# A change to a kernel

A Trainium2 kernel in Tile. Each change is traced through the code before it is run; then its result is given, and at the end why.

## The inputs

From the reference program:

~~~python
D_MODEL = 1024
BATCH = 1
SEQ = 512
DEPTH = 1
DEC_BATCH = 1
DEC_SEQ = 64
PAST_LEN = 512
CHUNK = 64
N_META = 16
RMS_EPS = 1e-6
SSD_HEADS = 16
SSD_HEAD_DIM = 64
SSD_GROUPS = 2
SSD_HPG = SSD_HEADS // SSD_GROUPS
SSD_STATE = 64
SSD_WIDTH = SSD_HEADS * SSD_HEAD_DIM
CONV_W = 4
CONV_DIM = SSD_WIDTH + 2 * SSD_GROUPS * SSD_STATE
S5_WIDTH = D_MODEL // 2
S5_GROUP_CH = 16
S5_GROUPS = S5_WIDTH // S5_GROUP_CH
S5_STATE = 64
SB_HEADS = 8
SB_HEAD_DIM = 64
SB_WIDTH = SB_HEADS * SB_HEAD_DIM
SB_BLOCK = 128
SB_SCALE = 1.0 / math.sqrt(SB_HEAD_DIM)
N_BRANCH = 3
D_FF = 4 * D_MODEL
OFF_Z = 0
OFF_XBC = OFF_Z + SSD_WIDTH
OFF_DT = OFF_XBC + CONV_DIM
OFF_U = OFF_DT + SSD_HEADS
OFF_Q = OFF_U + S5_WIDTH
OFF_K = OFF_Q + SB_WIDTH
OFF_V = OFF_K + SB_WIDTH
OFF_GATE = OFF_V + SB_WIDTH
IN_COLS = OFF_GATE + N_BRANCH * D_MODEL
kernel_name = 'hybrid_ssd_s5_stickbreak_stream_step'
~~~

The reference program's inputs, by name, type and shape:

~~~text
x_prompt: float32 [1, 512, 1024]
x_sample: float32 [1, 64, 1024]
cache_k: float32 [1, 1, 512, 8, 64]
cache_v: float32 [1, 1, 512, 8, 64]
state_conv: float32 [1, 1, 3, 1280]
state_ssd: float32 [1, 1, 2, 8, 64, 64]
state_s5_re: float32 [1, 1, 32, 64]
state_s5_im: float32 [1, 1, 32, 64]
meta_tokens: float32 [16, 1024]
norm_mix: float32 [1, 1024]
w_in: float32 [1, 1024, 7440]
conv_w: float32 [1, 4, 1280]
conv_b: float32 [1, 1280]
dt_bias: float32 [1, 16]
a_log: float32 [1, 16]
d_ssd: float32 [1, 16]
norm_ssd: float32 [1, 1024]
lam_re: float32 [1, 32, 64]
lam_im: float32 [1, 32, 64]
log_step: float32 [1, 32]
b_re: float32 [1, 32, 64, 16]
b_im: float32 [1, 32, 64, 16]
c_re: float32 [1, 32, 16, 64]
c_im: float32 [1, 32, 16, 64]
d_s5: float32 [1, 32, 16]
w_glu: float32 [1, 512, 2048]
q_norm: float32 [1, 64]
k_norm: float32 [1, 64]
w_lift_a: float32 [1, 1024, 1024]
w_lift_c: float32 [1, 512, 1024]
w_out: float32 [1, 1024, 1024]
norm_ffn: float32 [1, 1024]
w_up: float32 [1, 1024, 4096]
w_down: float32 [1, 4096, 1024]
~~~

## The kernel

This version passes the check below. Parts that the changes do not touch are left out, as marked.

~~~python
import math
from contextlib import ExitStack, nullcontext
import concourse.bass as bass
import concourse.tile as tile
from concourse import mybir
F32 = mybir.dt.float32
F32R = mybir.dt.float32r
BF16 = mybir.dt.bfloat16
I32 = mybir.dt.int32
AF = mybir.ActivationFunctionType
OP = mybir.AluOpType
PSUM = bass.MemoryType.PSUM
DRAM = bass.MemoryType.DRAM
TP, TS = 528, 64
T = TP + TS
NM = 16
TA = T - NM
H = T // 2
NB, NBS = TP // 8, TS // 8
NX = NB + 1 + NBS + 1
MB = NM // 8
NY = NX - 1 - MB
XW = 3 + TP + 3 + TS
CW = XW - 3
EPS = 1e-6
PI_A, PI_B, PI_C = 3.140625, 9.67502593994140625e-4, 1.5099579909783765e-7
LN2_A, LN2_B = 0.693359375, -2.12194440e-4
MAGIC = 12582912.0
# ... lines 29 to 34 stand in the diff
def _fields(d, spec):
    o = 0
    for n, w in spec:
        d[n] = (o, w)
        o += w
    return o
NA = _fields(PA, [("norm_mix", 8), ("norm_ffn", 8), ("norm_ssd", 8), ("conv_w", 40), ("conv_b", 10),
                  ("d_ssd", 8), ("q_norm", 1), ("k_norm", 1), ("dt_bias", 16), ("a_log", 16),
# ... lines 43 to 45 left out
CST = {}
NC_ = _fields(CST, [("ident", 128), ("tri", 128), ("blk", 128), ("msk", 128), ("msk_s", 64), ("eye2", 16)])
# ... lines 48 to 59 left out
OUTS = {"y_out": (8, 128, TA), "k_out": (4, 128, T), "v_out": (4, 128, T), "conv_out": (128, 10, 6),
        "ssd_out": (2, 128, 512), "s5_out": (128, 4, 16)}
def pack(x):
    import numpy as np
    f = np.ascontiguousarray
    xc = np.concatenate([x["meta_tokens"], x["x_prompt"][0], x["x_sample"][0]], axis=0)
    out = {"xT": f(xc.T).reshape(8, 128, T)}
# ... lines 67 to 97 left out
    st = lambda v: v.reshape(16, 128).T
    gc = lambda v: v.reshape(16, 128, 16).transpose(1, 0, 2).reshape(128, 256)
    dp = np.zeros((8, 16, 32, 16), w_in.dtype)
# ... lines 101 to 124 left out
def unpack(r):
# ... lines 126 to 132 left out
    s5 = r["s5_out"].transpose(1, 2, 0).reshape(4, 1, 1, 32, 64)
# ... lines 134 to 137 left out
def body(tc, io):
    nc = tc.nc
    V, S, G, PE, SP = nc.vector, nc.scalar, nc.gpsimd, nc.tensor, nc.sync
    def pool(name, bufs, **kw):
        return tc.tile_pool(name=name, bufs=bufs, **kw)
    with ExitStack() as ctx:
        const = ctx.enter_context(pool("const", 1))
        keep = ctx.enter_context(pool("keep", 1))
        wraw = ctx.enter_context(pool("wraw", 3))
        wspl = ctx.enter_context(pool("wspl", SPLITS))
        ev = ctx.enter_context(pool("ev", 2))
        dram = ctx.enter_context(pool("dram", 1, space=DRAM))
        psd = ctx.enter_context(pool("psd", 3, space=PSUM))
        psz = ctx.enter_context(pool("psz", 1, space=PSUM))
        psg = ctx.enter_context(pool("psg", 3, space=PSUM))
        pa = const.tile([128, NA], F32, name="pa")
        SP.dma_start(pa, io["pa"])
        A = lambda n, i=0, w=1: pa[:, PA[n][0] + i:PA[n][0] + i + w]
# ... lines 156 to 158 left out
        C = lambda n: cst[:, CST[n][0]:CST[n][0] + CST[n][1]]
# ... lines 160 to 162 left out
        one, eps = col[:, 0:1], col[:, 1:2]
        ones = const.tile([128, 128], F32, name="ones")
# ... lines 165 to 168 left out
        def tt(e, o, a, b, op):
            e.tensor_tensor(o, a, b, op=op)
# ... lines 171 to 188 left out
        def rstd_of(p, ss, size, out, n, tag):
            l = p.tile([128, 296], F32, name=tag + "l", tag=tag + "l")[:, :n]
            S.activation(l, ss, AF.Ln, scale=1.0 / size, bias=eps)
            S.activation(out, l, AF.Exp, scale=-0.5)
            V.scalar_tensor_tensor(l, ss, size * EPS, out, op0=OP.add, op1=OP.mult)
            tt(V, l, l, out, OP.mult)
            V.scalar_tensor_tensor(out, l, -3.0 * size, out, op0=OP.add, op1=OP.mult)
        def sigmoid(a, out, scale=1.0):
# ... lines 197 to 219 left out
        def load(i):
            if i < len(UNITS) and i not in loaded:
                w = wraw.tile([128, 1024], F32, name="w_raw", tag="w_raw")
                with (urgent() if i > 2 else nullcontext()):
                    SP.dma_start(w, io["wts"][i])
# ... lines 225 to 245 left out
        def mm3(ps, wh, wl, kt, xh, xl, cols, base=0, start=True, stop=True):
            for k in range(kt):
                c = slice((base + k) * 128, (base + k + 1) * 128)
                PE.matmul(ps, wh[:, c], xh[:, k, cols], start=start and k == 0, stop=False)
                PE.matmul(ps, wh[:, c], xl[:, k, cols], start=False, stop=False)
                PE.matmul(ps, wl[:, c], xh[:, k, cols], start=False, stop=stop and k == kt - 1)
        halves = [slice(0, H), slice(H, T)]
# ... lines 253 to 265 stand in the diff
                ahead(i)
            if weave:
                pss = [psd.tile([128, 512], F32, name="ps_d", tag="d") for _ in parts]
                for k in range(kt):
                    for ps, cols in zip(pss, parts):
                        mm3(ps[:, :cols.stop - cols.start], w[0], w[1], 1, xh[:, k:k + 1], xl[:, k:k + 1], cols,
                            base=base + k, start=k == 0, stop=k == kt - 1)
                for ps, cols in zip(pss, parts):
                    evac(cols, ps[:, :cols.stop - cols.start])
                return w
            for cols in parts:
                n = cols.stop - cols.start
                ps = psd.tile([128, 512], F32, name="ps_d", tag="d")
# ... lines 279 to 294 stand in the diff
        n1 = tc.alloc_tile_pool(name="n1", bufs=1)
        hu = n1.tile([128, 8, T], F32R, name="hu")
        hv = n1.tile([128, 8, T], F32R, name="hv")
        xt = n1.tile([128, 8, T], F32, name="xt")
        pb = s5p.tile([128, NBP], F32, name="pb")
        load(0)
        for k in range(8):
            SP.dma_start(xt[:, k, :], io["xT"][k])
        load(1)
        SP.dma_start(pb, io["pb"])
        SP.dma_start(cst, io["cst"])
        prepare(0)
        ps = psz.tile([128, 1024], F32, name="ps_w", tag="z")
        for _ in range(WARM):
            PE.matmul(ps[:, 0:128], ones, ones, start=True, stop=True)
        sqs = []
        rstd = n1.tile([128, T], F32, name="rstd")
        for k in range(8):
            x, g = xt[:, k, :], gm[:, k:k + 1]
            V.tensor_scalar(hu[:, k, :], x, g, None, op0=OP.mult)
            V.scalar_tensor_tensor(hv[:, k, :], x, g, hu[:, k, :].bitcast(F32), op0=OP.mult, op1=OP.subtract)
            sq = rstd if k == 7 else n1.tile([128, T], F32, name="nsq", tag="nsq%d" % (0, 1, 2, 1, 2, 1, 2)[k])
            S.activation(sq, x, AF.Square)
            if 0 < k < 5:
                tt(G, sqs[0], sqs[0], sq, OP.add)
            else:
                sqs.append(sq)
        norm_end(ev, sqs, rstd, halves)
        ident = C("ident")
        identb = const.tile([128, 128], BF16, name="identb")
        V.tensor_copy(identb, ident)
# ... lines 326 to 328 left out
        V.tensor_copy(blkr, C("blk"))
# ... lines 330 to 333 left out
        sg = const.tile([128, 8], F32, name="sg")
# ... lines 335 to 345 left out
        z_scr = dram.tile([8, 128, T], F32, name="z_scr")
        kd_scr = dram.tile([512, 15 * 16], F32, name="kd_scr")
        yb_scr = dram.tile([512, 8 * NY], F32, name="yb_scr")
        ya_scr = dram.tile([8, 128, T], F32, name="ya_scr")
# ... lines 350 to 352 left out
        dtr = keep.tile([32, T], F32, name="dtr", tag="dtr")
        conv_o = keep.tile([128, 10, 6], F32, name="conv_o", tag="conv_o")
# ... lines 355 to 360 left out
        def etile(n, tag, w=T, dt=F32):
            return ev.tile([128, 608], dt, name=n, tag=tag, bufs=BUFS[tag])[:, :w]
# ... lines 363 to 379 left out
        def do_qk(name, m, g, dst, parts):
            qs = etile("qs", "ea")
            sq = etile("qsq", "eb")
            sh = etile("qsh", "eb", dt=F32R)
            sl = etile("qsl", "ec", dt=F32R)
            rq = etile("rq", "ec")
            def evac(cols, ps):
# ... lines 387 to 390 left out
                pn = psg.tile([128, 512], F32, name="ps_q", tag="g")
# ... lines 392 to 442 left out
        done = {}
        s5v = {}
        late = {}
        def s5_parts():
            sp = s5p
            B = lambda n: pb[:, PB[n][0]:PB[n][0] + PB[n][1]]
# ... lines 449 to 464 left out
            sn, cs = new("sn"), new("cs")
# ... lines 466 to 508 left out
            for n in (1, 2, 4):
                sh = [128, n, 16]
# ... lines 511 to 528 left out
            em_r = new("em_r", [128, 16, NX])
            em_i = new("em_i", [128, 16, NX])
# ... lines 531 to 535 left out
            while e < NB:
                n = min(e, NB - e, 8)
                sh = [128, 16, n]
# ... lines 539 to 550 left out
            for cd, cc in ((cd_r, v16("c_re")), (cd_i, cni)):
                G.memset(cd, 0.0)
                for gl in range(2):
                    pp = slice(64 * gl, 64 * gl + 64)
# ... lines 555 to 557 left out
        def s5():
            for _ in range(9):
                yield
            B, v16, r8, pr, pi, bb_r, bb_i, em_r, em_i, cni, cd_r, cd_i = (
                s5v[n] for n in "B v16 r8 pr pi bb_r bb_i em_r em_i cni cd_r cd_i".split())
            sp = tc.alloc_tile_pool(name="s5", bufs=1)
# ... lines 564 to 584 left out
            fs = lambda x: x.rearrange("p s c -> p (s c)")
            for q in range(8):
                ba_r = sp.tile([128, 2, 8, 16], F32, name="ba_r", tag="ba_r%d" % (q % 2))
                ba_i = sp.tile([128, 2, 8, 16], F32, name="ba_i", tag="ba_i%d" % (q % 2))
                for t in range(2):
                    sh = [128, 8, 16]
# ... lines 591 to 596 left out
                for t in range(2):
                    tq = 2 * q + t
                    for j, (ba, cd) in enumerate(((ba_r, cd_r), (ba_i, cd_i))):
                        PE.transpose(ps[:, 256 * j + 128 * t:256 * j + 128 * t + 128], fs(ba[:, t]), ident)
                        PE.matmul(psk[:, 32 * tq:32 * tq + 32], fs(ba[:, t]), fs(cd[:, tq]), start=j == 0, stop=j == 1,
                                  skip_group_check=True)
# ... lines 603 to 616 left out
                er, ei = em_r[:, ts, :], em_i[:, ts, :]
                m = [sp.tile([128, 2, NX], F32, name="mo%d" % j, tag="mo%d" % j) for j in range(4)]
# ... lines 619 to 623 left out
                tt(G, d_i[:, ts, :], m[2], m[3], OP.subtract)
                yield
            tt(V, kd, psk, B("d_pat"), OP.add)
            kds = kd_scr[:, :]
            SP.dma_start(kds[:, 0:112].rearrange("(p r) c -> p r c", r=4),
                         zero[:, 0:112].unsqueeze(1).to_broadcast([128, 4, 112]))
# ... lines 630 to 635 left out
            yy = new("yy", [128, 2, 16 * NX])
# ... lines 637 to 639 left out
            yield
            x_r = sp.tile([128, 16, NX], F32, name="x_r", tag="d_r")
            x_i = sp.tile([128, 16, NX], F32, name="x_i", tag="d_i")
            tt(V, fl(x_r), fl(em_r), yy[:, 0, :], OP.mult)
            tt(V, fl(x_i), fl(em_r), yy[:, 1, :], OP.mult)
            tt(V, yy[:, 1, :], fl(em_i), yy[:, 1, :], OP.mult)
            tt(V, yy[:, 0, :], fl(em_i), yy[:, 0, :], OP.mult)
            tt(G, fl(x_r), fl(x_r), yy[:, 1, :], OP.subtract)
            tt(G, fl(x_i), fl(x_i), yy[:, 0, :], OP.add)
            so = new("so", [128, 4, 16])
            for j, (xx, c) in enumerate(((x_r, NB), (x_i, NB), (x_r, NX - 1), (x_i, NX - 1))):
                G.tensor_copy(so[:, j, :], xx[:, :, c])
# ... lines 652 to 661 stand in the diff
                tz = sp.tile([128, 4, 128], F32, name="tz", tag="tz%d" % (it % 2))
                for s in range(8):
                    SP.dma_start(tz[16 * s:16 * s + 16, :, :], kv[:, gs, (7 - s) * 16:(7 - s) * 16 + 128])
                oc = sp.tile([128, 4, 8, 16], F32, name="oc", tag="oc%d" % (it % 2))
                od = sp.tile([128, 4, 8, 16], F32, name="od", tag="od")
                sh = [128, 4, 8, 16]
                for e, o, j in ((V, oc, 0), (G, od, 1)):
                    tt(e, o, p2[j][:, gl, :, t0:t0 + 4].rearrange("p s t -> p t s").unsqueeze(3).to_broadcast(sh),
                       cc[:, j].rearrange("p (h t c) -> p h t c", h=2, c=16)[:, gl, t0:t0 + 4].unsqueeze(2)
                       .to_broadcast(sh), OP.mult)
                tt(V, oc, oc, od, OP.add)
                yield
                ps = psg.tile([128, 512], F32, name="ps_y5", tag="g")
                for j in range(4):
# ... lines 676 to 682 stand in the diff
                c0 = 2.0 * math.sqrt(2.0 / math.pi)
                sq = sp.tile([128, 4 * NY], F32, name="gsq", tag="gsq")
                S.activation(sq, ps[:, :4 * NY], AF.Square)
                V.scalar_tensor_tensor(sq, sq, 1.0 / 0.044715, ps[:, :4 * NY], op0=OP.add, op1=OP.mult)
                sigmoid(sq, sq, 0.044715 * c0)
                tt(V, yv, pv, sq.rearrange("p (g b) -> p g b", b=NY), OP.mult)
                yield
            yo = yb_scr[:, :].rearrange("(g c) (s b) -> s c g b", c=16, b=NY)
            for s in range(8):
                SP.dma_start(yo[s], y_sb[16 * s:16 * s + 16, :, :])
            sp.release()
# ... lines 694 to 699 stand in the diff
                x = lp.tile([128, 608], F32, name="ybl", tag="gt%d" % (m % 3))[:, :8 * NY]
                SP.dma_start(x, yb_scr[128 * m:128 * m + 128, :])
                x = x.rearrange("p (s b) -> p b s", b=NY)
                n = NB - MB
                for b0, b1, t0, t1 in ((0, n, NM, TP), (n + 1, NY, TP, T)):
                    o = lambda i: ybx[:, i, t0:t1].rearrange("p (b s) -> p b s", s=8)
                    split(x[:, b0:b1, :], o(m), o(4 + m))
                yield
        def attention():
            ap = tc.alloc_tile_pool(name="attn", bufs=2)
            a1 = tc.alloc_tile_pool(name="attn1", bufs=1)
# ... lines 711 to 714 left out
            hs = [slice(0, 64), slice(64, 128)]
            keys = [NM + 128 * (b + 1) for b in range(4)]
            mm = lambda *a, **b: PE.matmul(*a, skip_group_check=True, **b)
            def weights(z, view, w1, w2, scans):
# ... lines 719 to 722 left out
                for c0, n in scans:
                    x = w1[:, c0:c0 + n][:, ::-1]
                    V.tensor_tensor_scan(x, one.to_broadcast([128, n]), x, 1.0, op0=OP.mult, op1=OP.mult)
# ... lines 726 to 743 left out
            def turn(w, wt, segs):
# ... lines 745 to 748 left out
                for j0 in range(0, len(full), 4):
# ... lines 750 to 754 left out
                    if j0:
                        S.activation(o, i, AF.Copy)
                    else:
                        V.tensor_copy(o, i)
                pt = psg.tile([128, 512], F32, name="ps_t", tag="g")
                for j, c in enumerate(small):
                    PE.transpose(pt[:NM, 128 * j:128 * j + 128], w[:, c:c + NM], ident)
                n = 128 * len(small)
                S.activation(wt[:NM, 896:896 + n], pt[:NM, :n], AF.Copy)
            for t in range(4):
                v = a1.tile([128, T], F32, name="av", tag="av")
                kc = a1.tile([128, 512], F32, name="akc", tag="akc")
                ks = a1.tile([128, TS], F32, name="aks", tag="aks")
                qs = a1.tile([128, TS], F32, name="aqs", tag="aqs")
                vc = ap.tile([128, 4, 128], F32, name="avc", tag="avc")
                q2, kh, kl = [], [], []
                for h in range(2):
                    kd = a1.tile([128, TP], F32, name="akd", tag="akd")
                    qd = a1.tile([128, 512], F32, name="aqd", tag="aqd")
                    for j in range(2):
                        SP.dma_start(kd[hs[j], :], io["k_out"][t, hs[h], 0:TP])
                        SP.dma_start(qd[hs[j], :], q_scr[t, hs[h], NM:TP])
                    a = ap.tile([128, TP], F32R, name="akh", tag="akh")
                    b = ap.tile([128, TP], F32R, name="akl", tag="akl")
                    c = ap.tile([128, 512], F32R, name="aq2", tag="aq2")
                    split(kd, a, b)
                    S.activation(c, qd, AF.Copy)
                    tt(V, c[64:128], qd[64:128], c[64:128].bitcast(F32), OP.subtract)
                    kh.append(a)
                    kl.append(b)
                    q2.append(c)
                SP.dma_start(v, io["v_out"][t])
                SP.dma_start(ks, io["k_out"][t, :, TP:T])
                SP.dma_start(qs, q_scr[t, :, TP:T])
# ... lines 789 to 794 stand in the diff
                    PE.transpose(ps[:, 128 * j:128 * j + 128], v[:, NM + 128 * j:NM + 128 * j + 128], ident)
                S.activation(vt[:, 0:4, :], ps.rearrange("p (j c) -> p j c", c=128), AF.Copy)
                ps = psg.tile([128, 512], F32, name="ps_v", tag="g")
                PE.transpose(ps[:NM, 0:128], v[:, 0:NM], ident)
                PE.transpose(ps[:TS, 128:256], v[:, TP:T], ident)
                S.activation(vt[:NM, 4, :], ps[:NM, 0:128], AF.Copy)
                S.activation(vt[:TS, 5, :], ps[:TS, 128:256], AF.Copy)
                oc = ap.tile([128, T], F32, name="aoc", tag="aoc")
                yield
# ... lines 804 to 807 left out
                for h in range(2):
                    z = psz.tile([128, 1024], F32, name="ps_z", tag="z")
# ... lines 810 to 813 left out
                    ws.append(w2)
                    yield
                    if h == 1:
                        wt = ap.tile([128, 1152], F32, name="awt", tag="awt")
                        turn(ws[0], wt, big)
                        wts.append(wt)
                        yield
                z = psz.tile([128, 1024], F32, name="ps_z", tag="z")
# ... lines 822 to 827 left out
                yield
# ... lines 829 to 876 left out
                ws_ = ap.tile([NM, 512], F32, name="awt2", tag="awt2")
                S.activation(ws_, pt[:NM, :], AF.Copy)
                yield
                po = psg.tile([128, 512], F32, name="ps_o", tag="g")
                for kt in range(2):
                    for h in range(2):
                        mm(po[hs[h], 128:256], vt[:, kt, hs[h]], wt[:, 384 * h + 128 * kt:384 * h + 128 * kt + 128],
                           start=kt == 0, stop=False)
                for h in range(2):
                    mm(po[hs[h], 128:256], vt[:NM, 4, hs[h]], ws_[:, 256 * h + 128:256 * h + 256], start=False, stop=True)
                for h in range(2):
                    mm(po[hs[h], 0:128], vt[:, 0, hs[h]], wt[:, 384 * h + 256:384 * h + 384], start=True, stop=False)
                for h in range(2):
                    mm(po[hs[h], 0:128], vt[:NM, 4, hs[h]], ws_[:, 256 * h:256 * h + 128], start=False, stop=True)
                V.tensor_copy(oc[:, NM:NM + 256], po[:, 0:256])
                wt = ap.tile([128, 1152], F32, name="awt", tag="awt")
                pt = psg.tile([128, 512], F32, name="ps_t", tag="g")
                for j in range(4):
                    PE.transpose(pt[:, 128 * j:128 * j + 128], w4[:, 128 * j:128 * j + 128], ident)
                V.tensor_copy(wt[:, 0:512], pt)
                pt = psg.tile([128, 512], F32, name="ps_t", tag="g")
                PE.transpose(pt[:TS, 0:128], w4[:, 512:576], ident)
                S.activation(wt[:TS, 512:640], pt[:TS, 0:128], AF.Copy)
                yield
                po = psg.tile([128, 512], F32, name="ps_o", tag="g")
                for kt in range(4):
                    for h in range(2):
                        mm(po[hs[h], 0:TS], vc[:, kt, hs[h]], wt[:, 128 * kt + 64 * h:128 * kt + 64 * h + 64],
                           start=kt == 0, stop=False)
                for h in range(2):
                    mm(po[hs[h], 0:TS], vt[:TS, 5, hs[h]], wt[:TS, 512 + 64 * h:512 + 64 * h + 64],
                       start=False, stop=True)
                V.tensor_copy(oc[:, TP:T], po[:, 0:TS])
                SP.dma_start(oc_scr[t, :, on], oc[:, on])
                yield
# ... lines 912 to 923 stand in the diff
            ps = psg.tile([128, 512], F32, name="ps_dt2", tag="g")
            for c, (t0, n) in enumerate(chunks):
                PE.matmul(ps[:n, 16 * c:16 * c + 16], dtr[:, t0:t0 + n], C("eye2")[:32, :], start=True, stop=True,
                          skip_group_check=True)
            p3 = ps[:, 0:96].rearrange("p (c h) -> p c h", h=16)
            bias = A("dt_bias", 0, 16)
            tt(V, xdt[:, 1:5, :], p3[:, 1:5, :], bias.unsqueeze(1).to_broadcast([128, 4, 16]), OP.add)
            tt(V, xdt[:NM, 0, :], p3[:NM, 0, :], bias[:NM], OP.add)
            tt(V, xdt[:TS, 5, :], p3[:TS, 5, :], bias[:TS], OP.add)
            f2 = lambda x: x.rearrange("p c h -> p (c h)")
            na = dp.tile([128, 16], F32, name="na")
            expd(dp, A("a_log", 0, 16), na, [128, 16], "ea_")
# ... lines 936 to 944 stand in the diff
            tt(V, s2, s1, s1, OP.mult)
            V.tensor_scalar(sp_, s2, 1.0 / 17, None, op0=OP.mult)
            for c in (15, 13, 11, 9, 7, 5, 3):
                V.scalar_tensor_tensor(sp_, sp_, 1.0 / c, s2, op0=OP.add, op1=OP.mult)
# ... lines 949 to 955 stand in the diff
            V.tensor_copy(dt[:NM, 0, :], s3[:NM, 0, :])
            V.tensor_copy(dt[:TS, 5, :], s3[:TS, 5, :])
            dta = dp.tile(sh, F32, name="dta", tag="s1")
            tt(V, dta, dt, na.unsqueeze(1).to_broadcast(sh), OP.mult)
            ps = psg.tile([128, 512], F32, name="ps_ac", tag="g")
# ... lines 961 to 1027 stand in the diff
                        PE.transpose(px[:n, 128 * j:128 * j + 128], xc[:, 4 * q + j, :n], ident)
# ... lines 1029 to 1042 stand in the diff
                pst = psg.tile([128, 512], F32, name="ps_st", tag="g")
                for g in range(2):
                    PE.matmul(pst[64 * g:64 * g + 64, :], e["bt"][:n, 64 * g:64 * g + 64],
                              e["xe"][:n, 8 * g:8 * g + 8, :].rearrange("p h d -> p (h d)"), start=True, stop=True,
                              skip_group_check=True)
                sn = d2.tile([128, 512], F32, name="st", tag="st")
                if st is None:
                    V.tensor_copy(sn, pst)
                else:
                    tt(V, sn.rearrange("p (h d) -> p h d", d=64), st.rearrange("p (h d) -> p h d", d=64),
                       bd[:, c, :].unsqueeze(2).to_broadcast([128, 8, 64]), OP.mult)
                    tt(V, sn, sn, pst, OP.add)
                return sn
# ... lines 1056 to 1064 stand in the diff
                            oo = slice(64 * (h % 2), 64 * (h % 2) + 64)
                            gg = slice(64 * (h // 8), 64 * (h // 8) + 64)
                            a, b = ((xd[:kk, h, :], ar[:kk, h, :n]),
# ... lines 1068 to 1120 stand in the diff
                with urgent():
                    for _ in range(4):
                        pull()
            if m < 2:
                for k in range(4):
# ... lines 1126 to 1142 stand in the diff
        def until(n):
            while n not in done:
                pull()
        until("s5")
        lp, ybx = late["p"], late["ybx"]
        mix = keep.tile([128, 8, T], F32, name="mix", tag="hl")
        def gate_tile(j, m):
            g = lp.tile([128, 608], F32, name="gt", tag="gt%d" % (m % 3))
            SP.dma_start(g[:, on], g_scr[j][m, :, on])
            return g
        until("attn")
        ocx = keep.tile([128, 8, T], F32R, name="ocx", tag="hh")
        for m in range(8):
            g = gate_tile(1, m)
            s = etile("gls", "ec")
# ... lines 1158 to 1162 left out
            w = dense(("glu", m), ybx[:, 0:4], ybx[:, 4:8], ev_b, kt=4, base=4)
            dense(None, ybx[:, 0:4], ybx[:, 4:8], ev_a, kt=4, base=0, w=w)
            if m >= 4:
                x = etile("ocl", "eb")
                SP.dma_start(x[:, on], oc_scr[m - 4, :, on])
                split(x[:, on], ocx[:, m - 4, on], ocx[:, m, on])
        for m2 in range(4):
            w = None
            for j in range(2):
                m = 2 * m2 + j
                g = gate_tile(2, m)
                def ev_c(cols, ps):
# ... lines 1175 to 1181 stand in the diff
        def scaled_split(x, g, hi, lo):
# ... lines 1183 to 1191 stand in the diff
            g = gate_tile(0, m)
            def ev_l(cols, ps):
                tt(V, g[:, cols], ps, g[:, cols], OP.mult)
# ... lines 1195 to 1201 stand in the diff
        rstd2 = lp.tile([128, 608], F32, name="rstd2", tag="gt2")[:, :T]
        for m in range(8):
            x = etile("xr", "eb")
            SP.dma_start(x[:, on], io["xT"][m, :, on])
            def ev_o(cols, ps):
                tt(V, x2[:, m, cols], ps, x[:, cols], OP.add)
            dense(("out", m), mxh, mxl, ev_o)
            scaled_split(x2[:, m, on], A("norm_ffn", m), x2h[:, m, on], x2l[:, m, on])
            if m == 0:
                S.activation(sa2[:, on], x2[:, m, on], AF.Square)
            else:
                sq = etile("sq2", "ec")
                S.activation(sq[:, on], x2[:, m, on], AF.Square)
                tt(G, sa2[:, on], sa2[:, on], sq[:, on], OP.add)
        for f in range(2):
            fh = [keep.tile([128, 8, T], F32R, name="fh%d" % j, tag=("hh", "hl")[j]) for j in range(2)]
            fl = [lp.tile([128, 8, T], F32R, name="fl0", tag="ybx"),
                  l2.tile([128, 8, T], F32R, name="fl1", tag="fl1")]
            for m in range(16):
                r = etile("fr", "eb")
                def ev_u(cols, ps):
                    S.activation(r[:, cols], ps, AF.Relu)
                dense(("up", 16 * f + m), x2h, x2l, ev_u)
                sq = etile("fs", "ec")
                tt(V, sq[:, on], r[:, on], r[:, on], OP.mult)
                split(sq[:, on], fh[m // 8][:, m % 8, on], fl[m // 8][:, m % 8, on])
                if f == 0 and m == 0:
                    norm_end(ev, [sa2], rstd2, live)
                    V.scalar_tensor_tensor(rstd2[:, on], rstd2[:, on], 0.25 / 1024 ** 2, rstd2[:, on], op0=OP.mult, op1=OP.mult)
            for m in range(8):
                ws = []
                for c in range(2):
                    w, i = fetch(("dn", (f, m, c)))
                    ahead(i)
                    ws.append(w)
                for cols in live:
                    n = cols.stop - cols.start
                    ps = psd.tile([128, 512], F32, name="ps_d", tag="d")
                    for c in range(2):
                        mm3(ps[:, :n], ws[c][0], ws[c][1], 8, fh[c], fl[c], cols, start=c == 0, stop=c == 1)
                    t = etile("ft", "ea")
                    tt(V, t[:, cols], ps[:, :n], rstd2[:, cols], OP.mult)
                    tt(V, x2[:, m, cols], x2[:, m, cols], t[:, cols], OP.add)
# ... lines 1245 to 1250 stand in the diff
    import concourse.bacc as bacc
    from concourse.bass_utils import run_bass_kernel_spmd
    arrays = pack({k: np.asarray(v) for k, v in inputs.items()})
    nc = bacc.Bacc("TRN2", target_bir_lowering=False, num_devices=1)
    io = {k: nc.dram_tensor(k, a.shape, mybir.dt.from_np(a.dtype), kind="ExternalInput").ap()
          for k, a in arrays.items()}
    for k, s in OUTS.items():
        io[k] = nc.dram_tensor(k, s, F32, kind="ExternalOutput").ap()
    with tile.TileContext(nc, schedule_with_timeline_sim=True) as tc:
        body(tc, io)
    r = run_bass_kernel_spmd(nc, [arrays], core_ids=[0]).results[0]
    return unpack(r)
~~~

## The check

Each version is built for the chip and then run in the instruction-level simulator with its race detector on. The run must end, and the outputs must be finite and agree with the reference within bounds. A version can fail by a data race, a semaphore race, a deadlock, NaN or inf, wrong values, a read of memory that it has not written, or a refusal by the build. The simulator fills memory that was never written with NaN and refuses most reads of bytes that still belong to an earlier tile. Tile gives a tile its slot at its first write; tiles of one tag take their slots in the order in which the code first writes them, while other ready work may be reordered; a deadlock over slots is found when the kernel is built. The race detector takes semaphore waits and drains, with what follows from them, as order. Queue order serves between TensorE's matmuls and transposes, except in the row-tile case below; on another engine it does not order a compute instruction's write after an earlier compute instruction's read, whatever the distance. It also counts as data races, when nothing orders them, two engines on one PSUM bank and 32-partition quadrant, reads included; two matmuls from different row tiles of one tiling mode into one bank and quadrant; and two Pool instructions in which different Q7 cores both read or both write the same 16 partitions, the cores being counted from each operand's start partition. A wait on an engine's compute instruction covers its earlier compute instructions. Most reads of SBUF or PSUM bytes last written under another tensor's name are refused, padding included.

## Change 1, to the kernel above

~~~diff
--- before.py
+++ after.py
@@ -29,6 +29,7 @@
 LEAD = 120
 WARM = 14
 SPLITS = 3
+PACE = {"s5_parts": 2.0, "s5": 1.25, "attention": 1.25, "ssd": 1.0}
 BUFS = {"ea": 3, "eb": 4, "ec": 3}
 PA = {}
 PB = {}
@@ -253,13 +254,19 @@
         live = [slice(NM, NM + TA // 2), slice(NM + TA // 2, T)]
         on = slice(NM, T)
         pulls = []
+        credit = [0.0]
         def pull():
             while pulls:
                 try:
-                    next(pulls[0])
+                    next(pulls[0][0])
                     return
                 except StopIteration:
                     pulls.pop(0)
+        def side(kt):
+            credit[0] += pulls[0][1] * kt / 8 if pulls else 0.0
+            while credit[0] >= 1.0:
+                credit[0] -= 1.0
+                pull()
         def dense(u, xh, xl, evac, kt=8, base=0, w=None, parts=live, weave=False):
             if w is None:
                 w, i = fetch(u)
@@ -279,16 +286,15 @@
                 mm3(ps[:, :n], w[0], w[1], kt, xh, xl, cols, base=base)
                 with urgent():
                     evac(cols, ps[:, :n])
-                for _ in range(2):
-                    pull()
+                side(kt)
             return w
-        def norm_end(p, parts_of, out, parts):
+        def norm_end(p, parts_of, out, parts, size=1024):
             for cols in parts:
                 n = cols.stop - cols.start
                 ps = psg.tile([128, 512], F32, name="ps_n", tag="g")
                 for j, x in enumerate(parts_of):
                     PE.matmul(ps[:, :n], ones, x[:, cols], start=j == 0, stop=j == len(parts_of) - 1)
-                rstd_of(p, ps[:, :n], 1024, out[:, cols], n, "rs")
+                rstd_of(p, ps[:, :n], size, out[:, cols], n, "rs")
         gm = const.tile([128, 8], F32, name="gm")
         V.tensor_scalar(gm, A("norm_mix", 0, 8), -0.5 / 1024, None, op0=OP.mult)
         s5p = tc.alloc_tile_pool(name="s5p", bufs=1)
@@ -652,10 +658,10 @@
             SP.dma_start(io["s5_out"], so)
             yield
             y_sb = sp.tile([128, 32, NY], F32, name="y_sb", tag="yy")
-            xs = [s5p.tile([128, 16, NX], F32, name="xs%d" % gl, tag=("em_r", "em_i")[gl])[:, :, :NY] for gl in range(2)]
+            xs = [s5p.tile([128, 16, NX], F32, name="xs%d" % gl, tag=("em_r", "em_i")[gl]) for gl in range(2)]
             for gl in range(2):
                 for ri, x in enumerate((x_r, x_i)):
-                    SP.dma_start(xs[gl][64 * ri:64 * ri + 64], x[64 * gl:64 * gl + 64, :, MB:NX - 1])
+                    SP.dma_start(xs[gl][64 * ri:64 * ri + 64], x[64 * gl:64 * gl + 64])
             for it in range(8):
                 t0, gl = 4 * (it // 2), it % 2
                 gs = slice(2 * t0 + gl, 2 * t0 + 8, 2)
@@ -676,7 +682,7 @@
                     o = ps[:, j * NY:(j + 1) * NY]
                     PE.matmul(o, tz[:, j, :], ub[:, 2 * (t0 + j) + gl, MB + 1:NX], start=True, stop=False,
                               skip_group_check=True)
-                    PE.matmul(o, fs(oc[:, j]), xs[gl][:, t0 + j, :], start=False, stop=True, skip_group_check=True)
+                    PE.matmul(o, fs(oc[:, j]), xs[gl][:, t0 + j, MB:NX - 1], start=False, stop=True, skip_group_check=True)
                 yield
                 pv = ps[:, :4 * NY].rearrange("p (g b) -> p g b", b=NY)
                 yv = y_sb[:, gs, :]
@@ -694,6 +700,7 @@
             s5p.release()
             late["p"] = lp = tc.alloc_tile_pool(name="late", bufs=1)
             late["ybx"] = ybx = lp.tile([128, 8, T], F32R, name="ybx", tag="ybx")
+            late["dt"] = tc.alloc_tile_pool(name="dtp", bufs=1)
             done["s5"] = True
             yield
             for m in range(4):
@@ -789,6 +796,8 @@
                 SP.dma_start(kc, io["kc"][t])
                 SP.dma_start(vc, io["vc"][:, :, 128 * t:128 * t + 128])
                 yield
+                if t == 0:
+                    yield from steps()
                 vt = ap.tile([128, 6, 128], F32, name="avt", tag="avt")
                 ps = psg.tile([128, 512], F32, name="ps_v", tag="g")
                 for j in range(4):
@@ -912,12 +921,12 @@
             a1.release()
             ap.release()
             done["attn"] = True
-        def ssd():
-            dp = tc.alloc_tile_pool(name="ssd", bufs=1)
-            d2 = tc.alloc_tile_pool(name="ssd2", bufs=2)
-            tri = C("tri")
-            SP.dma_start(io["conv_out"], conv_o)
-            chunks = [(0, NM)] + [(NM + 128 * c, 128) for c in range(4)] + [(TP, TS)]
+        tri = C("tri")
+        chunks = [(0, NM)] + [(NM + 128 * c, 128) for c in range(4)] + [(TP, TS)]
+        sv = {}
+        def steps():
+            kp = late["dt"]
+            dp = tc.alloc_tile_pool(name="dtt", bufs=1)
             sh = [128, 6, 16]
             xdt = dp.tile(sh, F32, name="xdt")
             G.memset(xdt, 0.0)
@@ -936,9 +945,10 @@
             V.tensor_scalar(na, na, -1.0, None, op0=OP.mult)
             yield
             w96 = [128, 96]
-            e1, s1, s2, sp_ = (dp.tile(w96, F32, name=n, tag=n) for n in ("e1", "s1", "s2", "sp_"))
+            e1, s1, s2 = (dp.tile(w96, F32, name=n, tag=n) for n in ("e1", "s1", "s2"))
             V.scalar_tensor_tensor(s1, f2(xdt), -1.0, f2(xdt), op0=OP.mult, op1=OP.min)
             expd(dp, s1, e1, w96, "ed_")
+            sp_ = dp.tile(w96, F32, name="sp_", tag="ed_q")
             V.tensor_scalar(s1, e1, 2.0, None, op0=OP.add)
             V.reciprocal(s1, s1)
             tt(V, s1, s1, e1, OP.mult)
@@ -949,7 +959,7 @@
             V.scalar_tensor_tensor(sp_, sp_, 1.0, s1, op0=OP.add, op1=OP.mult)
             V.tensor_scalar(sp_, sp_, 2.0, None, op0=OP.mult)
             V.scalar_tensor_tensor(sp_, f2(xdt), 0.0, sp_, op0=OP.max, op1=OP.add)
-            dt = dp.tile(sh, F32, name="dt", tag="e1")
+            dt = kp.tile(sh, F32, name="dt")
             G.memset(dt, 0.0)
             s3 = sp_.rearrange("p (c h) -> p c h", h=16)
             V.tensor_copy(dt[:, 1:5, :], s3[:, 1:5, :])
@@ -961,67 +971,63 @@
             PE.matmul(ps[:, 0:96], tri, f2(dta), start=True, stop=True, skip_group_check=True)
             PE.matmul(ps[:, 96:192], ones, f2(dta), start=True, stop=True, skip_group_check=True)
             PE.matmul(ps[:96, 256:384], f2(dta), tri, start=True, stop=True, skip_group_check=True)
-            acm = dp.tile(sh, F32, name="acm", tag="s2")
+            acm = kp.tile(sh, F32, name="acm")
             V.tensor_copy(f2(acm), ps[:, 0:96])
             tot = dp.tile(sh, F32, name="tot", tag="ed_r")
             V.tensor_copy(f2(tot), ps[:, 96:192])
             acr = dp.tile([96, 128], F32, name="acr")
             V.tensor_copy(acr, ps[:96, 256:384])
             SP.dma_start(ac_scr[:, :], acr)
-            tend = dp.tile(sh, F32, name="tend")
+            tend = kp.tile(sh, F32, name="tend")
             tt(V, tend, tot, acm, OP.subtract)
             S.activation(tend, tend, AF.Exp)
-            bd = dp.tile([128, 6, 8], F32, name="bd")
+            bd = kp.tile([128, 6, 8], F32, name="bd")
             S.activation(bd[0:64], tot[0:64, :, 0:8], AF.Exp)
             S.activation(bd[64:128], tot[64:128, :, 8:16], AF.Exp)
             yield
+            sv.update(dt=dt, acm=acm, tend=tend, bd=bd)
+            dp.release()
+        def ssd():
+            yp = late["y"] = tc.alloc_tile_pool(name="late_y", bufs=1)
+            ya = late["ya"] = yp.tile([128, 8, T], F32, name="ya", tag="x2")
+            dp = tc.alloc_tile_pool(name="ssd", bufs=1)
+            d2 = tc.alloc_tile_pool(name="ssd2", bufs=2)
+            dt, acm, tend, bd = (sv[n] for n in ("dt", "acm", "tend", "bd"))
+            SP.dma_start(io["conv_out"], conv_o)
             acd = ac_scr[:, :].rearrange("(c h) i -> c h i", h=16)
             env = {}
             def fetch_chunk(c):
+                if c > 5:
+                    return
                 t0, n = chunks[c]
                 xo = t0 if c < 5 else t0 + 3
                 e = env[c] = {}
                 e["xc"] = xc = d2.tile([128, 10, 128], F32, name="xc", tag="xc")
                 SP.dma_start(xc[:, :, :n], x_scr[:, :, xo:xo + n].rearrange("m p t -> p m t"))
-                if c == 0:
-                    return
-                e["zc"] = zc = dp.tile([128, 8, 128], F32, name="zc", tag="zc")
-                e["ar"] = ar = d2.tile([128, 16, 128], F32, name="ar", tag="ar")
-                e["a2"] = a2 = dp.tile([128, 8, 128], F32, name="a2", tag="a2")
-                SP.dma_start(ar[:n, :, :n], acd[c, :, :n].unsqueeze(0).to_broadcast([n, 16, n]))
-                for g in range(2):
-                    SP.dma_start(a2[64 * g:64 * g + 64, :, :n],
-                                 acd[c, 8 * g:8 * g + 8, :n].unsqueeze(0).to_broadcast([64, 8, n]))
-                SP.dma_start(zc[:, :, :n], z_scr[:, :, t0:t0 + n].rearrange("m p t -> p m t"))
-            def prep(c):
+                if c > 0:
+                    e["ar"] = ar = d2.tile([128, 16, 128], F32, name="ar", tag="ar")
+                    SP.dma_start(ar[:, :, :n], acd[c, :, :n].unsqueeze(0).to_broadcast([128, 16, n]))
+            def turned(c):
                 t0, n = chunks[c]
                 e = env[c]
                 xc = e["xc"]
                 e["bt"] = bt = d2.tile([128, 128], F32, name="bt", tag="bt")
+                pb_ = psg.tile([128, 512], F32, name="ps_bt", tag="g")
+                PE.transpose(pb_[:n, 0:128], xc[:, 8, :n], ident)
                 if c > 0:
-                    ar, a2 = e["ar"], e["a2"]
-                    pc = [psg.tile([128, 512], F32, name="ps_cb%d" % g, tag="g") for g in range(2)]
                     for g in range(2):
                         pp = slice(64 * g, 64 * g + 64)
-                        PE.matmul(pc[g][:n, 0:n], xc[pp, 8, :n], xc[pp, 9, :n], start=True, stop=True,
-                                  skip_group_check=True)
-                    cb = dp.tile([128, 2, 128], F32, name="cb")
-                    for g in range(2):
-                        tt(V, cb[:n, g, :n], pc[g][:n, 0:n], tri[:n, :n], OP.mult)
-                    tt(V, ar[:n, :, :n], acm[:n, c, :].unsqueeze(2).to_broadcast([n, 16, n]), ar[:n, :, :n], OP.subtract)
-                    S.activation(ar[:n, :, :n], ar[:n, :, :n], AF.Relu)
-                    S.activation(ar[:n, :, :n], ar[:n, :, :n], AF.Exp, scale=-1.0)
-                    S.activation(a2[:, :, :n], a2[:, :, :n], AF.Exp)
-                    tt(G, a2[:, :, :n], a2[:, :, :n], xc[:, 9, :n].unsqueeze(1).to_broadcast([128, 8, n]), OP.mult)
-                    yield
-                pb_ = psg.tile([128, 512], F32, name="ps_bt", tag="g")
-                PE.transpose(pb_[:n, 0:128], xc[:, 8, :n], ident)
+                        PE.matmul(pb_[:n, 128 + 128 * g:128 + 128 * g + n], xc[pp, 8, :n], xc[pp, 9, :n], start=True,
+                                  stop=True, skip_group_check=True)
                 S.activation(bt[:n], pb_[:n, 0:128], AF.Copy)
+                if c > 0:
+                    e["cb"] = cb = dp.tile([128, 2, 128], F32, name="cb")
+                    tt(V, cb[:n, :, :n], pb_[:n, 128:384].rearrange("p (g i) -> p g i", i=128)[:, :, :n],
+                       tri[:n, :n].unsqueeze(1).to_broadcast([n, 2, n]), OP.mult)
                 e["xd"] = xd = d2.tile([128, 16, 64], F32, name="xd", tag="xd")
                 e["xe"] = xe = dp.tile([128, 16, 64], F32, name="xe", tag="xe")
                 if n == 64:
                     G.memset(xd[64:128], 0.0)
-                    G.memset(ar[64:128, :, :n], 0.0)
                 for q in range(2):
                     px = psg.tile([128, 512], F32, name="ps_x", tag="g")
                     for j in range(4):
@@ -1029,14 +1035,29 @@
                     tt(V, xd[:n, 8 * q:8 * q + 8, :], px[:n].rearrange("p (h d) -> p h d", d=64),
                        dt[:n, c, 8 * q:8 * q + 8].unsqueeze(2).to_broadcast([n, 8, 64]), OP.mult)
                 tt(G, xe[:n], xd[:n], tend[:n, c, :].unsqueeze(2).to_broadcast([n, 16, 64]), OP.mult)
-                if c > 0:
-                    for g in range(2):
-                        tt(V, ar[:n, 8 * g:8 * g + 8, :n], ar[:n, 8 * g:8 * g + 8, :n],
-                           cb[:n, g, :n].unsqueeze(1).to_broadcast([n, 8, n]), OP.mult)
-                    e["yw"] = yw = d2.tile([128, 8, 128], F32, name="yw", tag="yw")
-                    tt(G, yw[:, :, :n], xc[:, 0:8, :n], A("d_ssd", 0, 8).unsqueeze(2).to_broadcast([128, 8, n]),
-                       OP.mult)
-                yield
+            def decay(c):
+                t0, n = chunks[c]
+                e = env[c]
+                xc, ar = e["xc"], e["ar"]
+                e["a2"] = a2 = d2.tile([128, 8, 128], F32, name="a2", tag="a2")
+                for g in range(2):
+                    pp = slice(64 * g, 64 * g + 64)
+                    S.activation(a2[pp, :, :n], ar[pp, 8 * g:8 * g + 8, :n], AF.Exp)
+                tt(G, a2[:, :, :n], a2[:, :, :n], xc[:, 9, :n].unsqueeze(1).to_broadcast([128, 8, n]), OP.mult)
+                tt(V, ar[:n, :, :n], acm[:n, c, :].unsqueeze(2).to_broadcast([n, 16, n]), ar[:n, :, :n], OP.subtract)
+                if n == 64:
+                    G.memset(ar[64:128, :, :n], 0.0)
+                S.activation(ar[:n, :, :n], ar[:n, :, :n], AF.Relu)
+                S.activation(ar[:n, :, :n], ar[:n, :, :n], AF.Exp, scale=-1.0)
+            def weigh(c):
+                t0, n = chunks[c]
+                e = env[c]
+                ar, cb = e["ar"], e["cb"]
+                for g in range(2):
+                    tt(V, ar[:n, 8 * g:8 * g + 8, :n], ar[:n, 8 * g:8 * g + 8, :n],
+                       cb[:n, g, :n].unsqueeze(1).to_broadcast([n, 8, n]), OP.mult)
+                tt(G, ya[:, :, t0:t0 + n], e["xc"][:, 0:8, :n], A("d_ssd", 0, 8).unsqueeze(2).to_broadcast([128, 8, n]),
+                   OP.mult)
             def state(c, st):
                 t0, n = chunks[c]
                 e = env[c]
@@ -1056,9 +1077,9 @@
             def outputs(c, st):
                 t0, n = chunks[c]
                 e = env[c]
-                xd, ar, a2, yw = e["xd"], e["ar"], e["a2"], e["yw"]
+                xd, ar, a2 = e["xd"], e["ar"], e["a2"]
                 kk = 128 if n == 64 else n
-                py = psz.tile([128, 1024], F32, name="ps_y", tag="z")
+                e["py"] = py = psz.tile([128, 1024], F32, name="ps_y", tag="z")
                 for h0 in range(0, 8, 2):
                     for step in range(2):
                         for h in (h0, h0 + 1, h0 + 8, h0 + 9):
@@ -1068,53 +1089,67 @@
                                     (st[gg, 64 * (h % 8):64 * (h % 8) + 64], a2[gg, h % 8, :n]))[step]
                             PE.matmul(py[oo, 128 * (h // 2):128 * (h // 2) + n], a, b, start=step == 0, stop=step == 1,
                                       skip_group_check=True)
-                yn = yw[:, :, :n]
-                tt(V, yn, py.rearrange("p (m i) -> p m i", i=128)[:, :, :n], yn, OP.add)
-                tt(V, yn, yn, e["zc"][:, :, :n], OP.mult)
-                e["sq"] = sq = dp.tile([128, 8, 128], F32, name="sq", tag="sq")
-                S.activation(sq[:, :, :n], yn, AF.Square)
-                tt(G, sq[:, 0:7:2, :n], sq[:, 0:7:2, :n], sq[:, 1:8:2, :n], OP.add)
-                tt(G, sq[:, 0:5:4, :n], sq[:, 0:5:4, :n], sq[:, 2:7:4, :n], OP.add)
-            def finish(c):
+            def gather(c):
                 t0, n = chunks[c]
                 e = env.pop(c)
-                yw, sq = e["yw"], e["sq"]
-                pn = psg.tile([128, 512], F32, name="ps_sn", tag="g")
-                for g in range(2):
-                    PE.matmul(pn[:, g * n:g * n + n], ones, sq[:, 4 * g, :n], start=True, stop=True,
-                              skip_group_check=True)
-                rs = dp.tile([128, 256], F32, name="rsd")
-                rstd_of(dp, pn[:, :2 * n], 512, rs[:, :2 * n], 2 * n, "rd")
-                for g in range(2):
-                    tt(V, yw[:, 4 * g:4 * g + 4, :n], yw[:, 4 * g:4 * g + 4, :n],
-                       rs[:, g * n:g * n + n].unsqueeze(1).to_broadcast([128, 4, n]), OP.mult)
-                SP.dma_start(ya_scr[:, :, t0:t0 + n].rearrange("m p t -> p m t"), yw[:, :, :n])
+                o = ya[:, :, t0:t0 + n]
+                tt(V, o, e["py"].rearrange("p (m i) -> p m i", i=128)[:, :, :n], o, OP.add)
             fetch_chunk(0)
             fetch_chunk(1)
-            yield from prep(0)
+            for _ in range(3):
+                yield
+            turned(0)
+            yield
             st = state(0, None)
-            yield from prep(1)
+            yield
+            turned(1)
+            fetch_chunk(2)
+            yield
+            decay(1)
+            yield
+            weigh(1)
+            yield
             for c in range(1, 6):
                 if c < 5:
-                    fetch_chunk(c + 1)
+                    turned(c + 1)
+                    yield
+                    decay(c + 1)
+                    yield
                 outputs(c, st)
+                sn = state(c, st)
                 if c == 4:
-                    sp4 = state(c, st)
-                    SP.dma_start(io["ssd_out"][0], sp4)
+                    SP.dma_start(io["ssd_out"][0], sn)
                     st = dp.tile([128, 512], F32, name="st0")
                     SP.dma_start(st, io["ssd0"])
                 else:
-                    st = state(c, st)
+                    st = sn
+                fetch_chunk(c + 2)
                 yield
                 if c < 5:
-                    yield from prep(c + 1)
-                finish(c)
+                    weigh(c + 1)
+                gather(c)
                 yield
             SP.dma_start(io["ssd_out"][1], st)
             d2.release()
             dp.release()
             done["ssd"] = True
-        pulls.append(s5_parts())
+            late["n"] = tc.alloc_tile_pool(name="late_n", bufs=1)
+            sas = late["sa"] = [keep.tile([128, T], F32, name="sa0", tag="dtr"), late["n"].tile([128, T], F32, name="sa1")]
+            yield
+            for g in range(2):
+                sa = sas[g]
+                for m in range(4 * g, 4 * g + 4):
+                    z = etile("zl", "eb")
+                    SP.dma_start(z[:, on], z_scr[m, :, on])
+                    tt(V, ya[:, m, on], ya[:, m, on], z[:, on], OP.mult)
+                    if m % 4 == 0:
+                        S.activation(sa[:, on], ya[:, m, on], AF.Square)
+                    else:
+                        S.activation(z[:, on], ya[:, m, on], AF.Square)
+                        tt(V, sa[:, on], sa[:, on], z[:, on], OP.add)
+                    yield
+            done["gated"] = True
+        pulls.append((s5_parts(), PACE["s5_parts"]))
         for m in range(4):
             do_u(m)
             if m == 0:
@@ -1126,17 +1161,17 @@
                     normalise(4 * m + k)
         n1.release()
         do_dt()
-        pulls.append(s5())
+        pulls.append((s5(), PACE["s5"]))
         for m in range(4):
             do_qk("q", m, qg, q_scr, live)
             do_v(m)
             do_qk("k", m, kg, io["k_out"], halves)
-        pulls.append(attention())
+        pulls.append((attention(), PACE["attention"]))
         for m in range(10):
             do_xbc(m)
         for m in range(8):
             do_z(m)
-        pulls.append(ssd())
+        pulls.append((ssd(), PACE["ssd"]))
         for j in (1, 2, 0):
             for m in range(8):
                 do_gate(j, m)
@@ -1175,7 +1210,14 @@
                     tt(V, g[:, cols], ps, g[:, cols], OP.mult)
                 w = dense(("lc", m2), ocx[:, 0:4], ocx[:, 4:8], ev_c, kt=4, base=4 * j, w=w)
                 tt(G, mix[:, m, on], mix[:, m, on], g[:, on], OP.add)
-        until("ssd")
+        until("gated")
+        yp, ya = late["y"], late["ya"]
+        for g in range(2):
+            sa = late["sa"][g]
+            norm_end(ev, [sa], sa, live, 512)
+            for m in range(4 * g, 4 * g + 4):
+                tt(V, ya[:, m, on], ya[:, m, on], sa[:, on], OP.mult)
+        late["n"].release()
         l2 = tc.alloc_tile_pool(name="late2", bufs=1)
         yah = l2.tile([128, 8, T], F32R, name="yah", tag="yah")
         yal = l2.tile([128, 8, T], F32R, name="yal", tag="yal")
@@ -1183,9 +1225,7 @@
             S.activation(hi, x, AF.Copy, scale=g)
             V.scalar_tensor_tensor(lo, x, g, hi.bitcast(F32), op0=OP.mult, op1=OP.subtract)
         for m in range(8):
-            x = etile("yal_", "eb")
-            SP.dma_start(x[:, on], ya_scr[m, :, on])
-            scaled_split(x[:, on], sg[:, m:m + 1], yah[:, m, on], yal[:, m, on])
+            scaled_split(ya[:, m, on], sg[:, m:m + 1], yah[:, m, on], yal[:, m, on])
         mxh = keep.tile([128, 8, T], F32R, name="mxh", tag="hh")
         mxl = lp.tile([128, 8, T], F32R, name="mxl", tag="ybx")
         for m in range(8):
@@ -1195,7 +1235,7 @@
             dense(("la", m), yah, yal, ev_l)
             tt(V, mix[:, m, on], mix[:, m, on], g[:, on], OP.add)
             split(mix[:, m, on], mxh[:, m, on], mxl[:, m, on])
-        x2 = l2.tile([128, 8, T], F32, name="x2", tag="x2")
+        x2 = yp.tile([128, 8, T], F32, name="x2", tag="x2")
         x2h = l2.tile([128, 8, T], F32R, name="x2h", tag="yah")
         x2l = l2.tile([128, 8, T], F32R, name="x2l", tag="yal")
         sa2 = keep.tile([128, T], F32, name="sa2", tag="dtr")
@@ -1245,6 +1285,8 @@
                 if f == 1:
                     SP.dma_start(io["y_out"][m], x2[:, m, on])
         l2.release()
+        yp.release()
+        late["dt"].release()
         lp.release()
 def kernel(**inputs):
     import numpy as np
~~~

### Trace

1. Hunks, in order.
- `PACE`, `credit`, `side(kt)`: the fixed two `pull()` calls per dense part become a fractional credit; only the interleaving of the generators changes.
- `norm_end` gains `size`, default 1024.
- `xs` keeps full width NX; its DMA copies all columns; the slice `MB:NX - 1` moves to the matmul operand.
- New pool `dtp` (`late["dt"]`), opened after `late`.
- `yield from steps()` inside attention at `t == 0`; `steps` holds the dt work, pool `dtt`; `dt`, `acm`, `tend`, `bd` go to `dtp`; `sp_` takes tag `ed_q`.
- `ssd`: pool `late_y` with `ya`; `ar` loaded on 128 partitions; `a2` computed from `ar`; `prep` split into `turned`, `decay`, `weigh`; both `cb` matmuls and the `bt` transpose go into one `pb_` tile (tag `g`).
- `outputs` keeps `py`; `gather` adds it into `ya`; gating and squares move behind the chunks (`sa0` tag `dtr`, `sa1` pool `late_n`).
- `until("gated")`, `norm_end(..., 512)`, `x2` from `yp`, new releases.

2. `xs`. NB = 66, NBS = 8, NX = 76, MB = 2, NY = 73. `MB:NX - 1` is 2:75, 73 columns, equal to the width of `o`. `x_r` and `x_i` are written over all 76 columns through `fl(x_r)`, `fl(x_i)`, so the wider DMA reads written bytes. Values unchanged.

3. Pace and names. Is `late["dt"]` set when `steps` starts? `pull()` advances only `pulls[0]`, and `attention` is queued behind `s5`, so `s5` has run out first, and its line `late["dt"] = ...` with it. `steps` reads `dtr`, written by `do_dt()` before `s5` is appended. `sv` is filled inside attention, which ends before `ssd` starts. Slower pacing traces reads of scratch later, relative to the dense units: attention at 1.25 against 2. `side` with empty `pulls` adds 0.0. `weave` returns before `side`. The `until` loops drain what remains: `"gated"` is set just before `ssd` returns. Nothing arises here.

4. Pool order. Opened: `late`, `dtp`, `attn`, `attn1`, `dtt`. `dtt` is released inside `steps`, then `a1`, `ap`. Then `late_y`, `ssd`, `ssd2`; `d2`, `dp` released; `late_n` opened, released before `late2`; at the end `l2`, `yp`, `dtp`, `lp`. Every release is the reverse of its opening. The SBUF total cannot be formed, since tiles of attention are left out; `dtt` now lives beside the attention pools and `ya` (8 × 592 × 4 = 18,944 B) beside `ssd`, while `zc`, `sq`, `yw` go.

5. `sp_` on tag `ed_q`. It is first written at `V.tensor_scalar(sp_, s2, 1.0 / 17, ...)`, after `expd(dp, s1, e1, w96, "ed_")` has produced `e1`. The body of `expd` is left out. On the printed lines `e1` has its own tag, so the slot is free once `expd` ends.

6. `turned(0)`: n = 16, c = 0. Only `PE.transpose(pb_[:16, 0:128], ...)`, then the ScalarE copy. One writer, one reader, ordered by data.

7. `turned(1)`: n = 128. `pb_` is `[128, 512]` fp32, 2 KiB a partition, one bank. TensorE writes in order:
- transpose into columns 0:128, operand on 128 partitions;
- g = 0: `pb_[:128, 128:256]`, operands `xc[0:64, 8]`, `xc[0:64, 9]`;
- g = 1: `pb_[:128, 256:384]`, operands `xc[64:128, 8]`, `xc[64:128, 9]`.

The Trainium skill, TensorE: Matmul & The Clock Gate, says the row position of a tile is the partition where the operands start in SBUF, and that small-K matmuls in distinct row groups run concurrently. So g = 0 is row tile 0 and g = 1 is row tile 64, both with K = 64 and M = 128: one tiling mode. Both outputs start at partition 0 and cover all four quadrants of the same bank.

8. Does anything order the two? They are neighbours on TensorE: the loop `for g in range(2)` holds nothing else. They share inputs only as readers and write disjoint columns, and no ScalarE or VectorE access to `pb_` lies between them: `S.activation(bt[:n], ...)` is traced after the loop. No semaphore wait falls between them, only queue order. The Trainium skill, PSUM — Partial Sum Buffer, states that different row tiles may not access one bank at the same time, that software must synchronise them, and that disjoint addresses in one bank and quadrant still collide. The check says queue order does not serve across row tiles and counts exactly this pair as a data race. The removed lines closed it: `pc = [psg.tile(...) for g in range(2)]` gave each row tile its own bank. That protection is gone. For c = 2..4 the same holds; for c = 5, n = 64, M = 64, both write quadrants 0 and 1 of one bank. The pair races from `turned(1)` on, on every schedule.

9. Values in `pb_`. Each `start=True` clears bits over the bank, not data; nothing accumulates, so columns 0:128 survive. ScalarE's read of 0:128 and VectorE's read of 128:384 are two engines on one bank, which Tile's bank tracker serializes within a tile.

10. `outputs` for comparison. Order h = 0, 1, 8, 9, step 0 then step 1. In step 1, h = 0, 1 use rows 0:64 and write columns 0:128 (bank 0 of `py`); h = 8, 9 use rows 64:128 and write columns 512:640 (bank 1). Row tiles meet different banks here.

11. `decay`. `ar[pp, 8g:8g+8, :n]` is read on all 128 partitions, which the widened DMA now writes; the values equal the old `a2` load. These reads precede the in-place subtract and, for c = 5, `G.memset(ar[64:128, :, :n], 0.0)`; Tile orders those writes after the reads. `outputs(5)` reads `kk` = 128 rows, the upper half zero in both `ar` and `xd`.

12. Slots. `xc`, `ar` (2 slots): `fetch_chunk(2)` reuses the `xc` slot of chunk 0, whose readers are all in `turned(0)`. At c = 1, `fetch_chunk(3)` follows `weigh(1)` and `outputs(1)`, the last readers of slot 1. At c = 3, `fetch_chunk(5)` follows `weigh(3)`, traced in trip 2. `cb` (1 slot): `weigh(c+1)` precedes `turned(c+2)`. `xe` (1 slot): `turned(c+1)` is traced before `state(c)`, so the Pool write of the new `xe` waits for the `state(c)` matmuls, which sit later on TensorE. Those need `bt`, the old `xe` and a `g` slot; the `g` tiles of `turned(c+1)` are freed by ScalarE and VectorE reads, not by that Pool write. But `decay(c+1)` puts the `a2` product on Pool after it; `outputs(c)` uses the older `a2`. No cycle. `py` (1 slot) is freed by `gather(c)` before `outputs(c+1)`.

13. Tail. `ya` columns 16:592 are written by `weigh(1..5)`, covering `on`. `norm_end(ev, [sa], sa, live, 512)`: the matmul reads `sa[:, cols]`, 288 columns, before `rstd_of` overwrites them; the halves are disjoint and 288 ≤ 296. `sa0` takes `dtr` after `steps`; `x2` takes the slot of `ya` after `scaled_split`.

14. Weighing. Indices, slots and values close on the printed lines. An SBUF refusal at the build is possible but not shown. The two K = 64 matmuls of `turned` into the single bank `pb_` are certain, first at chunk 1. The forecast is a data race on PSUM.

Verdict before the run: it fails with a data race (chance of passing: 7 in 100).

### Result

The version failed with a data race.

~~~text
PsumBankConflict: PSUM bank conflict (core 0): PE WRITE(ps_bt_6008) and the earlier PE WRITE(ps_bt_6008) both use PSUM bank 6, partitions 0-31, and nothing orders them: the earlier instruction is PE instruction #3304 and engine PE is only synchronized with PE instructions through #3252. PSUM collision: two Tensor Engine matmuls from different row tiles (stationary operands at SBUF partitions 0 and 64, tiling mode 64x128) write the same PSUM bank quadrant (partitions 0-127 and 0-127) without ordering. The PE array runs different row tiles of one tiling mode concurrently; on trn2 this is NRT error 1004 (PSUM_COLLISION) at 4 or more fp32 columns per matmul and silently wrong sums at 1-2 columns.
Prior Instruction I-6010 :  PE Matmult out=[dt.float32@ps_bt_6008_set+128:[[512, 128], [1, 128]]] in=[dt.float32@xc_5825_set+1152:[[1280, 64], [1, 128]], dt.float32@xc_5825_set+1024:[[1280, 64], [1, 128]]] start_tensor_calc=True stop_tensor_calc=True tile_size=(64, 128) tile_position=(0, 0) 
Current Instruction I-6011 :  PE Matmult out=[dt.float32@ps_bt_6008_set+256:[[512, 128], [1, 128]]] in=[dt.float32@xc_5825_set+83072:[[1280, 64], [1, 128]], dt.float32@xc_5825_set+82944:[[1280, 64], [1, 128]]] start_tensor_calc=True stop_tensor_calc=True tile_size=(64, 128) tile_position=(64, 0)  update:S[PE_49]+=3
~~~

## Trying a fix

Steps 7 and 8 found this fault: instructions I-6010 and I-6011 are the `g` = 0 and `g` = 1 matmuls of `turned(1)`, at row positions 0 and 64, mode 64x128, both in bank 6 under `ps_bt_6008`. A repair must give each row tile its own bank, as the removed `pc` did.

~~~diff
--- before.py
+++ after.py
@@ -1016,13 +1016,14 @@
                 PE.transpose(pb_[:n, 0:128], xc[:, 8, :n], ident)
                 if c > 0:
+                    pc = [pb_, psg.tile([128, 512], F32, name="ps_cb", tag="g")]
                     for g in range(2):
                         pp = slice(64 * g, 64 * g + 64)
-                        PE.matmul(pb_[:n, 128 + 128 * g:128 + 128 * g + n], xc[pp, 8, :n], xc[pp, 9, :n], start=True,
+                        PE.matmul(pc[g][:n, 128:128 + n], xc[pp, 8, :n], xc[pp, 9, :n], start=True,
                                   stop=True, skip_group_check=True)
                 S.activation(bt[:n], pb_[:n, 0:128], AF.Copy)
                 if c > 0:
                     e["cb"] = cb = dp.tile([128, 2, 128], F32, name="cb")
-                    tt(V, cb[:n, :, :n], pb_[:n, 128:384].rearrange("p (g i) -> p g i", i=128)[:, :, :n],
-                       tri[:n, :n].unsqueeze(1).to_broadcast([n, 2, n]), OP.mult)
+                    for g in range(2):
+                        tt(V, cb[:n, g, :n], pc[g][:n, 128:128 + n], tri[:n, :n], OP.mult)
                 e["xd"] = xd = d2.tile([128, 16, 64], F32, name="xd", tag="xd")
                 e["xe"] = xe = dp.tile([128, 16, 64], F32, name="xe", tag="xe")
~~~

The two K = 64 matmuls now write two live `g` tiles, hence two banks. The transpose shares a bank only with `g` = 0 and starts at the same partition 0. `turned` holds two of the three `g` slots, and both are freed by reads that need no later tile, so a slot deadlock is unlikely. Each `cb` half gets the same product. SBUF use is unchanged. The main risk is a fault after chunk 1 that the first stop hid. Chance of passing: 83 in 100.

The patched version passed the check.

The run confirms the cure on the simulator; the patched version was not run on a chip. Each row tile of `turned` now writes its own bank, and no order between the two matmuls is added. The sentence before the patch that a repair must give each row tile its own bank is too strict: a semaphore wait by which the second matmul starts only after the first has finished would also meet the rule. Given up is part of the merge: a second `g` slot is taken for c > 0, and the `cb` product is two VectorE instructions again. `outputs` already keeps its row tiles in different banks, so nothing printed there needs mending. No fault hidden behind the first one showed.

## Why change 1 failed

The rule comes from the Trainium skill, PSUM — Partial Sum Buffer: different row tiles may not access one bank at the same time, and software must synchronise them. Queue order does not. In the kernel before the change, `pc = [psg.tile(...) for g in range(2)]` protected these matmuls with one bank per row tile. The fault is real on a chip too: at 128 fp32 columns per matmul that page gives error 1004.

The trace in hindsight. Steps 7 and 8 decided it, with the right pair, columns and rule. In step 12, the line on `xe`, "the Pool write of the new `xe` waits for the `state(c)` matmuls", with "No cycle", holds: both versions built. Its "last readers of slot 1" at c = 1 holds only if read as the slots of chunk 1: chunk 0 has no `ar` tile, so chunk 1 takes the first `ar` slot but the second `xc` slot. The order it states is right for both. Steps 4 and 5 rested on left-out lines (attention tiles, `expd`). The build and the patched version, unchanged there, settle SBUF space and the `ed_q` slot.

To carry over. When a change merges several PSUM tiles into one bank-sized tile, list the start partition of each matmul's operands: two K = 64 matmuls of one tiling mode from partitions 0 and 64 into the same bank and quadrant can collide even on disjoint columns when only queue order stands between them. Give each its own tile, or order the second after the first with a wait.
